# Tile context set to linearised order for the whole two-layer trunk kernel

A Trainium2 kernel in Tile, reviewed for correctness before it was run.

## The reference

~~~python
import jax, jax.numpy as jnp
from jax import lax
import numpy as np
D_MODEL = 1024
BATCH = 1
SEQ = 512
DEPTH = 2
N_A_LAYERS = DEPTH // 2
N_B_LAYERS = DEPTH - N_A_LAYERS
FOX_HEADS = 16
FOX_HEAD_DIM = D_MODEL // FOX_HEADS
FOX_WIDTH = FOX_HEADS * FOX_HEAD_DIM
FOX_IN_COLS = 3 * FOX_WIDTH + FOX_HEADS
MLA_HEADS = 8
QK_NOPE_DIM = 128
QK_ROPE_DIM = 64
V_HEAD_DIM = 128
Q_LORA_RANK = 384
KV_LORA_RANK = 256
ROPE_BASE = 10000.0
D_FF = 4 * D_MODEL
Q_BLOCK = 128
EPS = 1e-6
kernel_name = "yoco_fox_mla_hybrid"
def rms_norm(x, g):
    xf = x.astype(jnp.float32)
    y = xf * lax.rsqrt(jnp.mean(xf * xf, axis=-1, keepdims=True) + EPS)
    return (y * g.astype(jnp.float32)).astype(x.dtype)
def sq_relu_mlp(h, w_up, w_down):
    return jnp.square(jax.nn.relu(h @ w_up)) @ w_down
def rope_tables(seq_len, dim):
    inv = 1.0 / (ROPE_BASE ** (jnp.arange(0, dim, 2, dtype=jnp.float32) / dim))
    ang = jnp.arange(seq_len, dtype=jnp.float32)[:, None] * inv[None, :]
    return jnp.cos(ang), jnp.sin(ang)
def apply_rope(t, cos, sin):
    cos = cos.astype(t.dtype)
    sin = sin.astype(t.dtype)
    half = t.shape[-1] // 2
    t1, t2 = t[..., :half], t[..., half:]
    return jnp.concatenate([t1 * cos - t2 * sin, t2 * cos + t1 * sin], axis=-1)
def causal_block_attention(logits_fn, q_parts, v):
    B, S = v.shape[0], v.shape[1]
    nb = S // Q_BLOCK
    blocks = tuple(jnp.moveaxis(t.reshape((B, nb, Q_BLOCK) + t.shape[2:]), 1, 0) for t in q_parts)
    kpos = jnp.arange(S)
    def one_block(args):
        i, qb = args
        logits = logits_fn(qb)
        qpos = i * Q_BLOCK + jnp.arange(Q_BLOCK)
        logits = jnp.where(kpos[None, :] <= qpos[:, None], logits, -jnp.inf)
        p = jax.nn.softmax(logits, axis=-1).astype(v.dtype)
        return jnp.einsum('bhqk,bkhd->bqhd', p, v)
    out = lax.map(one_block, (jnp.arange(nb), blocks))
    return jnp.moveaxis(out, 0, 1).reshape((B, S) + out.shape[3:])
def fox_mixer(h, w_in, b_f, w_out):
    B, S, _ = h.shape
    proj = h @ w_in
    q = proj[..., :FOX_WIDTH].reshape(B, S, FOX_HEADS, FOX_HEAD_DIM)
    k = proj[..., FOX_WIDTH:2 * FOX_WIDTH].reshape(B, S, FOX_HEADS, FOX_HEAD_DIM)
    v = proj[..., 2 * FOX_WIDTH:3 * FOX_WIDTH].reshape(B, S, FOX_HEADS, FOX_HEAD_DIM)
    f_logit = proj[..., 3 * FOX_WIDTH:].astype(jnp.float32) + b_f.astype(jnp.float32)
    cum = jnp.cumsum(jax.nn.log_sigmoid(f_logit), axis=1)
    c_keys = jnp.transpose(cum, (0, 2, 1))
    scale = FOX_HEAD_DIM ** -0.5
    def logits_fn(qb):
        q_blk, c_blk = qb
        s = jnp.einsum('bqhd,bkhd->bhqk', q_blk, k, preferred_element_type=jnp.float32) * scale
        return s + jnp.transpose(c_blk, (0, 2, 1))[..., None] - c_keys[:, :, None, :]
    ctx = causal_block_attention(logits_fn, (q, cum), v)
    return ctx.reshape(B, S, FOX_WIDTH) @ w_out
def mla_shared_kv(stream, kv_norm_g, w_kv_a, kv_a_norm_g, w_kv_b, cos, sin):
    B, S, _ = stream.shape
    src = rms_norm(stream, kv_norm_g)
    kv_a = src @ w_kv_a
    c_kv = rms_norm(kv_a[..., :KV_LORA_RANK], kv_a_norm_g)
    k_rope = apply_rope(kv_a[..., KV_LORA_RANK:], cos, sin)
    kv_b = (c_kv @ w_kv_b).reshape(B, S, MLA_HEADS, QK_NOPE_DIM + V_HEAD_DIM)
    k_nope = kv_b[..., :QK_NOPE_DIM]
    v = kv_b[..., QK_NOPE_DIM:]
    return k_nope, k_rope, v
def mla_mixer(h, w_q_a, q_a_norm_g, w_q_b, w_out, k_nope, k_rope, v, cos, sin):
    B, S, _ = h.shape
    c_q = rms_norm(h @ w_q_a, q_a_norm_g)
    q = (c_q @ w_q_b).reshape(B, S, MLA_HEADS, QK_NOPE_DIM + QK_ROPE_DIM)
    q_nope = q[..., :QK_NOPE_DIM]
    q_rope = apply_rope(q[..., QK_NOPE_DIM:], cos[:, None, :], sin[:, None, :])
    scale = (QK_NOPE_DIM + QK_ROPE_DIM) ** -0.5
    def logits_fn(qb):
        qn, qr = qb
        s = jnp.einsum('bqhd,bkhd->bhqk', qn, k_nope, preferred_element_type=jnp.float32)
        s = s + jnp.einsum('bqhr,bkr->bhqk', qr, k_rope, preferred_element_type=jnp.float32)
        return s * scale
    ctx = causal_block_attention(logits_fn, (q_nope, q_rope), v)
    return ctx.reshape(B, S, MLA_HEADS * V_HEAD_DIM) @ w_out
def setup_inputs(seed: int = 0) -> dict:
    key = jax.random.key(seed)
    ks = jax.random.split(key, 24)
    def w(k, shape, fan_in):
        return jax.random.normal(k, shape, jnp.float32) * (fan_in ** -0.5)
    def gain(k, shape):
        return 1.0 + 0.02 * jax.random.normal(k, shape, jnp.float32)
    return {
        "x": jax.random.normal(ks[0], (BATCH, SEQ, D_MODEL), jnp.float32),
        "norm_mix_g": gain(ks[1], (DEPTH, D_MODEL)),
        "norm_ffn_g": gain(ks[2], (DEPTH, D_MODEL)),
        "fox_w_in": w(ks[3], (N_A_LAYERS, D_MODEL, FOX_IN_COLS), D_MODEL),
        "fox_b_f": 1.0 + 0.1 * jax.random.normal(ks[4], (N_A_LAYERS, FOX_HEADS), jnp.float32),
        "fox_w_out": w(ks[5], (N_A_LAYERS, FOX_WIDTH, D_MODEL), FOX_WIDTH),
        "kv_norm_g": gain(ks[6], (D_MODEL,)),
        "mla_w_kv_a": w(ks[7], (D_MODEL, KV_LORA_RANK + QK_ROPE_DIM), D_MODEL),
        "mla_kv_a_norm_g": gain(ks[8], (KV_LORA_RANK,)),
        "mla_w_kv_b": w(ks[9], (KV_LORA_RANK, MLA_HEADS * (QK_NOPE_DIM + V_HEAD_DIM)), KV_LORA_RANK),
        "mla_w_q_a": w(ks[10], (N_B_LAYERS, D_MODEL, Q_LORA_RANK), D_MODEL),
        "mla_q_a_norm_g": gain(ks[11], (N_B_LAYERS, Q_LORA_RANK)),
        "mla_w_q_b": w(ks[12], (N_B_LAYERS, Q_LORA_RANK, MLA_HEADS * (QK_NOPE_DIM + QK_ROPE_DIM)), Q_LORA_RANK),
        "mla_w_out": w(ks[13], (N_B_LAYERS, MLA_HEADS * V_HEAD_DIM, D_MODEL), MLA_HEADS * V_HEAD_DIM),
        "ffn_w_up": w(ks[14], (DEPTH, D_MODEL, D_FF), D_MODEL),
        "ffn_w_down": w(ks[15], (DEPTH, D_FF, D_MODEL), D_FF),
        "final_norm_g": gain(ks[16], (D_MODEL,)),
    }
def reference(x, norm_mix_g, norm_ffn_g, fox_w_in, fox_b_f, fox_w_out, kv_norm_g,
              mla_w_kv_a, mla_kv_a_norm_g, mla_w_kv_b, mla_w_q_a, mla_q_a_norm_g,
              mla_w_q_b, mla_w_out, ffn_w_up, ffn_w_down, final_norm_g):
    S = x.shape[1]
    cos, sin = rope_tables(S, QK_ROPE_DIM)
    k_nope = k_rope = v_shared = None
    for layer in range(DEPTH):
        h = rms_norm(x, norm_mix_g[layer])
        if layer < N_A_LAYERS:
            x = x + fox_mixer(h, fox_w_in[layer], fox_b_f[layer], fox_w_out[layer])
        else:
            b = layer - N_A_LAYERS
            x = x + mla_mixer(h, mla_w_q_a[b], mla_q_a_norm_g[b], mla_w_q_b[b], mla_w_out[b],
                              k_nope, k_rope, v_shared, cos, sin)
        x = x + sq_relu_mlp(rms_norm(x, norm_ffn_g[layer]), ffn_w_up[layer], ffn_w_down[layer])
        if layer == N_A_LAYERS - 1:
            k_nope, k_rope, v_shared = mla_shared_kv(x, kv_norm_g, mla_w_kv_a, mla_kv_a_norm_g,
                                                     mla_w_kv_b, cos, sin)
    return rms_norm(x, final_norm_g)
_drawn_inputs = setup_inputs
def setup_inputs(seed=0):
    import zlib
    import numpy as np
    out = dict(_drawn_inputs(seed))
    spreads = {}
    factors = {'norm_mix_g': 3.684,
     'kv_norm_g': 8.0,
     'mla_kv_a_norm_g': 8.0,
     'mla_q_a_norm_g': 8.0,
     'final_norm_g': 2.848}
    for name, (base, spread) in spreads.items():
        noise = np.random.default_rng([zlib.crc32(name.encode()), seed]).standard_normal(out[name].shape)
        drawn = base * np.exp(spread * noise) if base else spread * noise
        out[name] = __import__('jax').numpy.asarray(drawn.astype(out[name].dtype))
    for name, factor in factors.items():
        out[name] = (out[name] * factor).astype(out[name].dtype)
    return out
~~~

## The kernel before

This version passed the check below.

Parts that the change does not touch are left out, as marked.

~~~python
import math
from contextlib import ExitStack
import numpy as np
import concourse.bass as bass
import concourse.tile as tile
from concourse import mybir
from concourse._compat import with_exitstack
from concourse.masks import make_identity
F32 = mybir.dt.float32
F32R = mybir.dt.float32r
I32 = mybir.dt.int32
AF = mybir.ActivationFunctionType
ALU = mybir.AluOpType
P = 128
D = 1024
S = 512
NB = S // P
KD = D // P
FH = 16
FHD = 64
MH = 8
NOPE = 128
ROPE = 64
KVR = 256
QR = 384
DFF = 4096
EPS = 1e-6
QK_SCALES = (FHD**-0.5, 1.0)
SKEW = 3
# ... lines 30 to 33 left out
RSQRT_BITS = 0x5F3759DF
MASK = -3.0e38
HALF = 512
CHUNKS = (2, 2, 2, 1)
PRODUCTS = (("p1", "A11", "B11"), ("q5", "S1", "T1"), ("p6", "S2", "T2"), ("x3", "S4", "B22"), ("q7", "S3", "T3"), ("x2", "A12", "B21"), ("x4", "A22", "T4"))
STRAIGHT = {"x2": (0, 0), "x3": (0, 1), "x4": (1, 0)}
KORDER = (4, 5, 6, 7, 0, 1, 2, 3)
# ... lines 41 to 48 left out
GCOL, NG = gain_columns()
# ... lines 50 to 62 left out
PIECES = pieces()
APART = [i for n in ("fo", "mo") for i in [j for j, p in enumerate(PIECES) if p[0] == n][3:5]]
OFFS = np.concatenate([[0], np.cumsum([P * w for _, w in PIECES])]).tolist()
DOWN = OFFS[-1]
@with_exitstack
def trunk(ctx: ExitStack, tc: tile.TileContext, xT, wts, gains, fing, rope, out):
    nc = tc.nc
    const = ctx.enter_context(tc.tile_pool(name="const", bufs=1))
    wpool = ctx.enter_context(tc.tile_pool(name="wpool", bufs=3))
    rp = ctx.enter_context(tc.tile_pool(name="rp", bufs=RP1))
    tp_ = ctx.enter_context(tc.tile_pool(name="tmp", bufs=8))
    small = ctx.enter_context(tc.tile_pool(name="small", bufs=4))
    keep = ctx.enter_context(tc.tile_pool(name="keep", bufs=1, space=bass.MemoryType.DRAM))
    uid = [0]
    psum = {}
    def stage(name, **tags):
# ... lines 79 to 81 left out
        psum["pool"] = psum["stack"].enter_context(
            tc.tile_pool(name=f"ps_{name}", bufs=1, space=bass.MemoryType.PSUM, reuse_waits="tile")
# ... lines 84 to 88 left out
    def bank(tag, shape=(P, S)):
        return psum["pool"].tile(list(shape), F32, tag=tag, name=nm(tag), bufs=psum["tags"][tag])
    def rt(shape=(P, S)):
        return rp.tile(list(shape), F32R, tag="r", name=nm("r"))
    def tt(shape=(P, S)):
        return tp_.tile(list(shape), F32, tag="t", name=nm("t"))
# ... lines 95 to 98 left out
    gsb = const.tile([P, NG], F32, name="gsb")
    nc.scalar.dma_start(gsb, gains)
    ident = const.tile([P, P], F32, name="ident")
    make_identity(nc, ident)
    ones = const.tile([P, 1], F32, name="ones")
    nc.vector.memset(ones, 1.0)
    warm = const.tile([P, 1], F32, name="warm")
    nc.scalar.copy(warm, ones)
    maskz = const.tile([P, S], F32, name="maskz")
# ... lines 108 to 121 left out
    def emit_piece(n):
        name, w = PIECES[n]
        raw = wpool.tile([P, 1024], F32, tag="raw", name=nm("raw"), bufs=2)
# ... lines 125 to 131 left out
        hi = wpool.tile([P, 1024], F32R, tag="whi", name=nm("whi"))
        lo = wpool.tile([P, 1024], F32R, tag="wlo", name=nm("wlo"))
# ... lines 134 to 144 left out
    AHEAD = 1
# ... lines 146 to 181 left out
    def rstd_of(acc, dim, mult=1.0, tag="tp"):
        nb = acc.shape[-1] // P
        ss = bank(tag, (P, nb))
        for tb in range(nb):
            mm(ss[:, tb : tb + 1], acc[:, tb * P : (tb + 1) * P], ones, start=True, stop=True)
        return rsqrt_mean(ss, dim, mult)
    def rsqrt_mean(ss, dim, mult=1.0, alone=False):
        nb = ss.shape[-1]
        v, y, a = (small.tile([P, nb], F32, tag=f"rs{j}", name=nm("rs")) for j in range(3))
# ... lines 191 to 205 left out
    def along_tokens(r):
        nb = r.shape[-1]
        rb = bank("tp", (P, nb * P))
        for tb in range(nb):
            mm(rb[:, tb * P : (tb + 1) * P], r[:, tb : tb + 1].to_broadcast([P, P]), ident, start=True, stop=True)
        return rb
    def rstd_tile(r):
        rb = along_tokens(r)
        t = small.tile([P, S], F32, tag="rstd", name=nm("rstd"), bufs=2)
# ... lines 215 to 239 left out
    def soft_step(scs, n, biases):
        m, rs, r = (small.tile([P, 2], F32, tag=f"sm{j}", name=nm("sm"), bufs=4) for j in range(3))
# ... lines 242 to 262 left out
    def attention(pairs, apool, start, scores, values, fill, per_step, out_gen):
        bufs = {}
        def turn(st, e):
            p, i, Ls = st
            if (p, e) not in bufs:
                bufs[p, e] = [apool.tile([P, 13, P], F32R, tag=t, name=nm(t), bufs=3) for t in ("pth", "ptl")]
# ... lines 269 to 304 left out
    with ExitStack() as fx:
        vpool = fx.enter_context(tc.tile_pool(name="fox_v", bufs=12))
        apool = fx.enter_context(tc.tile_pool(name="fox_a", bufs=2))
        dpool = fx.enter_context(tc.tile_pool(name="fox_d", bufs=1, space=bass.MemoryType.DRAM))
# ... lines 309 to 342 left out
        def value_parts(q, tb, src):
            vt = vpool.tile([P, 4, 2, FHD], F32R, tag="v", name=nm("v"))
# ... lines 345 to 350 left out
        def forget_sums():
# ... lines 352 to 368 left out
            csc = dpool.tile([FH, S], F32, name="csc")
# ... lines 370 to 372 left out
        for kp in range(4):
            whi, wlo = piece("v")
            for tb in range(NB):
                for k2 in range(2):
                    k = kp * 2 + k2
                    c = slice(k2 * S, (k2 + 1) * S)
                    t = slice(tb * P, (tb + 1) * P)
                    three(accs[tb], whi[:, c], wlo[:, c], h[k][0][:, t], h[k][1][:, t], k == 0, k == KD - 1, flip=True)
            if kp == 0:
                qk[0] = [qk_parts(pp, scale) for pp, scale in zip(qk_ps, QK_SCALES)]
# ... lines 383 to 386 left out
        def v4_gen(q):
            ws = [piece("v4"), piece("v4")]
            for tb in range(NB):
                pp = bank("acc")[:, :256]
                t = slice(tb * P, (tb + 1) * P)
                for k in range(KD):
                    whi, wlo = ws[k // 4]
                    c = slice(k % 4 * 256, k % 4 * 256 + 256)
                    three(pp, whi[:, c], wlo[:, c], h[k][0][:, t], h[k][1][:, t], k == 0, k == KD - 1, flip=True)
                    if k == 3:
                        yield 6
# ... lines 398 to 400 left out
        def start(p):
            if p:
                fill.until(("qk", p))
            for q in (p, p + 1):
                if q < FH // 2 and q not in nbs:
                    nb = apool.tile([P, 2, S], F32, tag="nb", name=nm("nb"))
                    nc.sync.dma_start(nb, csc[2 * q : 2 * q + 2, :].partition_broadcast(P))
                    nbs[q] = nb
        def scores(p, i):
# ... lines 410 to 412 left out
            scs = [bank("sc"), bank("sc")]
            for a, b2, st, sp in ((qh, kh, True, False), (qh, kl, False, False), (ql, kh, False, True)):
                for e in range(2):
                    rows = slice(e * FHD, (e + 1) * FHD)
# ... lines 417 to 460 left out
    def out_proj(name, ctxs, res, outs):
        acc = tt()
        for f in range(KD):
            xf = f32(rt())
            nc.sync.dma_start(xf, res[:, f, :])
            if f < len(outs):
                op, w = outs[f]
                three(op, *w[KD - 1], *ctxs[KD - 1], False, True)
            else:
                op = bank("acc")
# ... lines 471 to 477 left out
    def ffn(acc, layer, tokens, after):
        gname = f"ffn{layer}"
        base = DOWN + layer * DFF * D
        with ExitStack() as fs:
            rawp = fs.enter_context(tc.tile_pool(name="mlp_raw", bufs=8, reuse_waits="tile"))
            sp = fs.enter_context(tc.tile_pool(name="mlp_s", bufs=4, reuse_waits="tile"))
# ... lines 484 to 486 left out
            def up_item(n):
                up = bank("go" if n < 4 * CHUNKS[0] and n % 2 else "up")
                linear(up, piece(gname), h)
                if state_["r2"] is None:
                    rs = rstd_of(acc, D, tag="go")
                    r2 = state_["r2"] = small.tile([P, NB], F32, tag="r2", name=nm("r2"))
                    nc.vector.tensor_tensor(r2, rs, rs, op=ALU.mult)
                hf, at = divmod(n, HALF // P)
                if at == 0:
                    s[hf] = sp.tile([P, HALF // P, S], F32, tag="s", name=nm("s"))
# ... lines 497 to 499 left out
            def raw(hf, a, b):
                if (hf, a, b) not in raws:
                    t = rawp.tile([P, 2, S], F32, tag="q", name=nm("q"))
# ... lines 503 to 528 left out
            def left(hf, kind):
                a11, a12, a21, a22 = (s[hf][:, k::2, t * 256 : (t + 1) * 256] for t in range(2) for k in range(2))
                if kind == "S1":
                    s1[hf] = sp.tile([P, 2, S // 2], F32, tag="s1", name=nm("s1"), bufs=2)
# ... lines 533 to 552 left out
            def down_item(chunk, i, hf):
# ... lines 554 to 568 left out
                for b in range(2):
                    t = slice(b * P, (b + 1) * P)
                    for j in range(2):
                        three(zs[b], whi[j], wlo[j], lhi[:, j, t], llo[:, j, t], begin and j == 0, end and j == 1, flip=True)
                if kept or not end:
                    return
# ... lines 575 to 597 left out
            def plain(hf):
# ... lines 599 to 608 left out
                for tb, o in order:
                    pp = bank("go")
                    t = slice(tb % 2 * P, tb % 2 * P + P)
                    for m in range(4):
                        k, j = divmod(m, 2)
                        lhi, llo = hs[tb // 2, k]
                        three(pp, *ws[k, o][j], lhi[:, j, t], llo[:, j, t], m == 0, m == 3, flip=True)
                    add_to(tb, o, pp)
                    after(tb, o)
# ... lines 618 to 635 left out
    xmid = keep.tile([P, KD, S], F32, name="xmid")
    for k in range(KD):
        nc.sync.dma_start(xmid[:, k, :], x[k])
    xkeep = keep.tile([P, KD, S], F32, name="xkeep")
# ... lines 640 to 661 left out
    rp2 = rpstack.enter_context(tc.tile_pool(name="rp2", bufs=RP2, reuse_waits="tile"))
    def rt2():
        return rp2.tile([P, S], F32R, tag="r2", name=nm("r2"))
    ctxs = []
    with ExitStack() as mx:
        apool = mx.enter_context(tc.tile_pool(name="mla_a", bufs=3))
        cpool = mx.enter_context(tc.tile_pool(name="mla_c", bufs=1))
        cost = cpool.tile([P, S], F32, name="cost")
        sint = cpool.tile([P, S], F32, name="sint")
# ... lines 671 to 713 left out
                        rs = rstd_of(acc, D)
                    elif q == 1:
                        rstd = rstd_tile(rs)
                        kv_t = [evac(t) for t in six[:2]]
                        kv_acc = squares(kv_t)
                    elif q == 2:
                        krh, krl = roped(evac(six[2]))
                    elif q == 3:
                        rs = rstd_of(kv_acc, KVR)
                        q_t.append(evac(six[3]))
                    elif q == 4:
                        ckv = normed(kv_t, rstd_tile(rs), "kva")
                        q_t.append(evac(six[4]))
                    else:
                        q_t.append(evac(six[5]))
        q_acc = squares(q_t)
        scale = float((NOPE + ROPE) ** -0.5)
        vh, kn, qn, qr = {}, {}, {}, {}
        def v_gen(half):
            whi, wlo = piece("kvb_v")
            for tb in range(NB):
                vp = bank("acc")
                t = slice(tb * P, (tb + 1) * P)
                for k in range(2):
                    c = slice(k * S, (k + 1) * S)
                    three(vp, whi[:, c], wlo[:, c], ckv[k][0][:, t], ckv[k][1][:, t], k == 0, k == 1, flip=True)
                vh[half, tb] = split(vp)
                yield 6
        def kn_gen(half):
            w = piece("kvb_n")
            for hd in range(4):
                kp_ = bank("acc")
                linear(kp_, w, ckv, nk=2, at=hd * 2 * P)
                kn[half * 4 + hd] = split(kp_)
                yield 6
        def q_gen(p):
            qp = bank("acc")
            linear(qp, piece("qb_r"), cq, nk=3)
            qr[p] = roped(qp)
            yield 9
            qw = piece("qb_n")
            for e in range(2):
                qp = bank("acc")
                linear(qp, qw, cq, nk=3, at=e * 3 * P)
                qn[2 * p + e] = split(qp)
                yield 9
        def scores(p, i):
            n = (i + 1) * P
            q = slice(i * P, n)
            scs = [bank("sc"), bank("sc")]
            qrh, qrl = qr[p]
            for e in range(2):
                a, b2 = qn[2 * p + e], kn[2 * p + e]
                three(scs[e][:, :n], a[0][:, q], a[1][:, q], b2[0][:, :n], b2[1][:, :n], True, False)
            for a, b2, sp in ((qrh, krh, False), (qrh, krl, False), (qrl, krh, True)):
                for e in range(2):
                    rows = slice(e * ROPE, (e + 1) * ROPE)
                    mm(scs[e][:, :n], a[rows, q], b2[rows, :n], start=False, stop=sp)
            return scs, n, [maskz[:, S - n :]] * 2
        def values(p, e, pth, ptl):
            hd = 2 * p + e
            cx = bank("tp")
            for j in range(NB):
                c = slice((hd % 4) * P, (hd % 4 + 1) * P)
                wh, wl = (v[:, c] for v in vh[hd // 4, j])
                mv = slice(4 * j, 3 * j + 4)
                three(cx[:, j * P :], wh, wl, pth[:, mv, :], ptl[:, mv, :], j == 0, j == NB - 1)
            ctxs.append(split(cx, rt2(), rt()))
        outs = []
        fill = Filler()
        fill.add("v0", v_gen(0))
        fill.add("kn0", kn_gen(0))
        fill.add("q0", q_gen(0))
        fill.add("q1", q_gen(1))
        fill.add("kn1", kn_gen(1))
        fill.add("q2", q_gen(2))
        fill.add("v1", v_gen(1))
        fill.add("q3", q_gen(3))
        def out_gen(tags):
            return out_begin("mo", tags, outs, lambda: len(ctxs), lambda k: ctxs[k])
        fill.add("out", out_gen(["acc"] * 3))
        fill.run(6)
        rs = rstd_of(q_acc, QR, scale)
        fill.until("v0")
        cq = normed(q_t, rstd_tile(rs), "qa")
        fill.until("q0")
        attention(MH // 2, apool, lambda p: fill.until(f"q{p}"), scores, values, fill, FILL2, out_gen)
        fill.until("out2")
    x = []
    acc = out_proj("mo", ctxs, xkeep, outs)
    rpstack.close()
    stage("mlp1", up=1, go=3, keep=4)
    xtok = [[f32(rt()) for _ in range(2)] for _ in range(NB)]
    fpool = ctx.enter_context(tc.tile_pool(name="fin", bufs=1, reuse_waits="tile"))
    gfin = fpool.tile([P, D], F32, name="gfin")
    nc.scalar.dma_start(gfin, fing.partition_broadcast(P))
    sums = fpool.tile([P, 2, NB], F32, name="sums")
    def finish(tb, o):
        junk = tt()
        nc.scalar.activation(out=junk, in_=xtok[tb][o], func=AF.Square, accum_out=sums[:, o, tb : tb + 1])
        if o:
            return
        ss = small.tile([P, 1], F32, tag="ss", name=nm("ss"))
        nc.vector.tensor_tensor(ss, sums[:, 0, tb : tb + 1], sums[:, 1, tb : tb + 1], op=ALU.add)
        rs = rsqrt_mean(ss, D, alone=True)
        for oh in (1, 0):
            t = tt()
            nc.vector.scalar_tensor_tensor(out=t, in0=xtok[tb][oh], scalar=rs, in1=gfin[:, oh * S : (oh + 1) * S], op0=ALU.mult, op1=ALU.mult)
            q = (nc.sync, nc.scalar)[oh]
            q.dma_start(out[tb * P : (tb + 1) * P, oh * S : (oh + 1) * S], t)
    for tb in range(NB):
        for o in range(2):
            pp = bank("go")
            for j in range(4):
                nc.tensor.transpose(pp[:, j * P : (j + 1) * P], x[4 * o + j][:, tb * P : (tb + 1) * P], ident)
            nc.scalar.copy(xtok[tb][o], pp)
    ffn(acc, 1, xtok, finish)
    psum["stack"].close()
    assert state["next"] == len(PIECES)
def _blk(w, cols):
    a = w[:, cols]
    return a.reshape(a.shape[0] // P, P, a.shape[1]).transpose(1, 0, 2)
def _cols(w, lo, n):
    return _blk(w, slice(lo, lo + n))
def _pack(i):
    W = FH * FHD
    parts = []
    fw = i["fox_w_in"][0]
    parts.append(_cols(fw, 3 * W, FH))
    parts += [_cols(fw, 0, P), _cols(fw, W, P)]
    b = _cols(fw, 2 * W, S)
    parts += [b[:, 2 * kp : 2 * kp + 2] for kp in range(4)]
    for p in range(1, 8):
        for q in range(2):
            if V4_BEFORE[q] == p:
                b = _cols(fw, 2 * W + (q + 2) * 256, 256)
                parts += [b[:, :4], b[:, 4:]]
        parts += [_cols(fw, p * P, P), _cols(fw, W + p * P, P)]
    parts += [_cols(i["fox_w_out"][0], f * P, P) for f in range(8)]
    def up(layer):
        return [_cols(i["ffn_w_up"][layer], f * P, P) for f in range(DFF // P)]
    def down(layer):
        w = i["ffn_w_down"][layer].reshape(DFF // HALF, 2, 2, P, 2, S)
        return [w[hf, :, a, :, b].transpose(1, 0, 2) for hf in range(DFF // HALF) for a in range(2) for b in range(2)]
    parts += up(0)
    ka = i["mla_w_kv_a"]
    r = _cols(ka, KVR, ROPE)
    six = [_cols(ka, 0, P), _cols(ka, P, P), np.concatenate([r, r], axis=2)]
    six += [_cols(i["mla_w_q_a"][0], b * P, P) for b in range(3)]
    for part in range(2):
        ks = list(KORDER[4 * part : 4 * part + 4])
        parts += [np.concatenate([six[2 * n][:, ks], six[2 * n + 1][:, ks]], axis=1) for n in range(3)]
    kb = i["mla_w_kv_b"].reshape(KVR, MH, 2, NOPE)
    v = kb[:, :, 1].reshape(KVR, MH * NOPE)
    qb = i["mla_w_q_b"][0].reshape(QR, MH, NOPE + ROPE)
    vs = [_cols(v, half * S, S) for half in range(2)]
    ns = [np.concatenate([_blk(kb[:, h, 0], slice(None)) for h in range(4 * half, 4 * half + 4)], axis=1) for half in range(2)]
    qs = []
    for p in range(4):
        qs.append(_blk(qb[:, 2 * p : 2 * p + 2, NOPE:].reshape(QR, 2 * ROPE), slice(None)))
        qs.append(np.concatenate([_blk(qb[:, 2 * p + e, :NOPE], slice(None)) for e in range(2)], axis=1))
    parts += [vs[0], ns[0]] + qs[:4] + [ns[1]] + qs[4:6] + [vs[1]] + qs[6:]
    parts += [_cols(i["mla_w_out"][0], f * P, P) for f in range(8)]
    parts += up(1)
    assert [x.size // P for x in parts] == [w for _, w in PIECES]
    parts += down(0) + down(1)
    return np.concatenate([np.ascontiguousarray(x).reshape(-1) for x in parts])
def _gains(i):
    out = np.zeros((P, NG), np.float32)
    def put(name, vec):
        c, w = GCOL[name]
        out[:, c : c + w] = vec.reshape(w, P).T
    put("mix0", i["norm_mix_g"][0])
    put("mix1", i["norm_mix_g"][1])
    put("ffn0", i["norm_ffn_g"][0])
    put("ffn1", i["norm_ffn_g"][1])
    put("kv", i["kv_norm_g"])
    put("kva", i["mla_kv_a_norm_g"])
    put("qa", i["mla_q_a_norm_g"][0])
    out[:FH, GCOL["bf"][0]] = i["fox_b_f"][0]
    return out
def _rope():
    inv = (np.float32(1.0) / np.float32(10000.0) ** (np.arange(0, ROPE, 2, dtype=np.float32) / np.float32(ROPE))).astype(np.float32)
    ang = np.arange(S, dtype=np.float32)[None, :] * inv[:, None]
    c, s = np.cos(ang), np.sin(ang)
    return np.stack([np.concatenate([c, c, c, c]), np.concatenate([-s, s, -s, s])]).astype(np.float32)
def kernel(**inputs):
    import concourse.bacc as _bacc
    from concourse.bass_utils import run_bass_kernel_spmd as _run
    i = {k: np.asarray(v) for k, v in inputs.items()}
    arrays = {
        "xT": np.ascontiguousarray(i["x"][0].T.reshape(KD, P, S).transpose(1, 0, 2)),
        "wts": _pack(i),
        "gains": _gains(i),
        "fing": np.ascontiguousarray(i["final_norm_g"].reshape(1, D)),
        "rope": _rope(),
    }
    nc = _bacc.Bacc("TRN2", target_bir_lowering=False, num_devices=1)
    args = [nc.dram_tensor(n, a.shape, mybir.dt.from_np(a.dtype), kind="ExternalInput").ap() for n, a in arrays.items()]
    args.append(nc.dram_tensor("out", (S, D), F32, kind="ExternalOutput").ap())
    with tile.TileContext(nc) as tc:
        trunk(tc, *args)
    r = _run(nc, [arrays], core_ids=[0])
    return np.ascontiguousarray(r.results[0]["out"])[None]
~~~

## The change

The kernel runs the full two-layer trunk (forgetting attention, MLA with shared KV, two squared-ReLU MLPs) in one Tile context, with split fp32r matmuls and hand-interleaved filler work. This version asks the Tile context to keep the instructions in the order in which the code traces them instead of letting the scheduler reorder by priority. The arithmetic, layouts, pools and buffer counts stay as they were, so the hand-written interleaving decides the order on every engine.

~~~diff
--- before.py
+++ after.py
@@ -910,8 +910,8 @@
     }
     nc = _bacc.Bacc("TRN2", target_bir_lowering=False, num_devices=1)
     args = [nc.dram_tensor(n, a.shape, mybir.dt.from_np(a.dtype), kind="ExternalInput").ap() for n, a in arrays.items()]
     args.append(nc.dram_tensor("out", (S, D), F32, kind="ExternalOutput").ap())
-    with tile.TileContext(nc) as tc:
+    with tile.TileContext(nc, linearize=True) as tc:
         trunk(tc, *args)
     r = _run(nc, [arrays], core_ids=[0])
     return np.ascontiguousarray(r.results[0]["out"])[None]
~~~

## The check

The check is the build for the chip, then a run in the instruction-level simulator with its race detector on. The run must end, and the outputs must be finite and agree with the reference within bounds. The ways it can end:

A. it passes
B. a data race: two accesses to the same memory (SBUF, PSUM or DRAM) that nothing orders, a PSUM bank conflict among them
C. a semaphore race: a wait that different increments can meet, or an increment or clear that is not ordered with a wait and can change what the wait sees
D. deadlock or hang: instructions wait on each other for ever, whether the build finds the cycle, the simulator stops, or the run times out
E. NaN or inf turns up in an output or on the way
F. wrong values: finite, but they differ from the reference by more than the check allows
G. a read of memory that was never written or still holds another tile's data, or an access out of bounds
H. the build refuses the kernel: no space, an operand or instruction that the hardware rules do not allow, or a check of the builder such as low-precision accumulation
I. the chip stops the program with an error

## The review, before the run

The only edit is `tile.TileContext(nc, linearize=True)`. Shapes, packing, gains, masks, PSUM start/stop flags and dtypes match a version that passed.

**Checked and judged safe**
- Numerics: the same instructions run on the same operands. The order within each accumulation group was already fixed by tile dependencies.
- Races: Tile still derives every semaphore from tile accesses. Added order can only remove overlap, so PSUM bank sharing and the DRAM round trips (`csc`, `xmid`, `xkeep`) are no weaker than before.
- Uninitialised reads: in program order every read already follows its write.
- Space: pools and `bufs` are unchanged. The sum of pool sizes does not depend on instruction order.

**What changes: slots**
A tile takes its slot at its first write. If no slot of its tag is free, that write waits for a release.

With reordering, later ready work can pass the blocked write and free the slot. With a fixed order, nothing after the blocked write can be placed. A release that depends on a later-traced instruction then never comes. The kernel is therefore safe only if no tag is oversubscribed at any point of the traced order.

**Weight pieces (least trust)**
`hi` and `lo` take tags `whi`/`wlo` in `wpool`, which has `bufs=3`. `AHEAD = 1` suggests that taking piece n also emits piece n+1.

In `v4_gen`, `ws = [piece("v4"), piece("v4")]` holds two pieces and emits a third. That is exactly three, and the slot reused belongs to an already finished piece. It is safe.

The output projection is tighter:
- `out_gen(["acc"] * 3)` begins three outputs. A second batch, awaited by `fill.until("out2")`, appears to begin two more.
- `APART` selects projection pieces 3 and 4 (`[3:5]`), apparently to hold them outside the three slots. Pieces 0, 1 and 2 then fill all three `whi` slots.
- Their last use is in `out_proj`: `three(op, *w[KD - 1], *ctxs[KD - 1], False, True)`. This is traced after `fill.until("out2")`.
- Taking piece 4 inside "out2" would emit piece 5, an ordinary `whi` tile and the fourth claimant.
- Its first write needs piece 0's slot, which is released by the f = 0 matmul traced later.

The reordering scheduler parks piece 5's split and proceeds to f = 0. A linear order cannot. The same pattern would occur for "fo" in layer 0, so it would show early. The body of `piece` is not shown, so a guard against this cannot be excluded.

**Other tags near the limit**
- `rt` (`RP1` slots of 2 KiB) holds `krh`/`krl`, and probably the split outputs `vh`, `kn`, `qn`, `qr`, plus the low ctx halves. If so, full `vh` and `kn` alone are 32 tiles, and two pairs of q add 12. Filler generators run ahead of attention, so the traced-order peak can exceed a pool tuned under reordering.
- `pth`/`ptl` have `bufs=3` for two heads per pair. Tile (p+1, 1) needs tile (p, 0)'s slot, so `values(p, 0)` must be traced first. `SKEW = 3` makes that depend on hidden lines.
- `nb` has two slots, and `start(p)` writes pair p+1 into pair p-1's slot. This is safe only if the last use of pair p-1's bias is traced before `start(p)`.
- Fox `v` has 12 slots for 16 tiles. The last four need an earlier quarter's `values` traced first.
- `xtok` takes eight `rt` tiles, written in allocation order through three `go` banks. Each bank is evacuated before its reuse, so the banks are fine. The `rt` count depends on `RP1`.

These are several independent places where a kernel tuned around slot waits need only once trace a write ahead of the release it needs. The builder would then report a slot deadlock. The kernel passes only if every tag fits in traced order.

Chances: A 22%, B 1%, C 1%, D 68%, E 1%, F 1%, G 1%, H 4%, I 1%.

Forecast: D

## The result

The version deadlocked.

~~~text
DeadlockException: Deadlock detected!
Tile whi601_2634 (needed by I-2636, InstTensorCopy from kernel.py::142) is waiting for a slot of tag 'whi' of pool 'wpool' (bufs=3); all of that tag's slots are held by whi484_2182, whi512_2290, whi516_2297.
If the tiles on a line above must be live at the same time, raise bufs= for their tag or give some of them another tag.
  line 914, in kernel: with tile.TileContext(nc, linearize=True) as tc:
~~~

## Why

**The fault.** The one changed line is `with tile.TileContext(nc, linearize=True) as tc:`. It conflicts with weight tiles whose uses are spread far apart in the code and which share three slots.

**Waiter and holders.** Line 142 is among the left-out lines 134 to 144, which follow these lines of `emit_piece`:
- `hi = wpool.tile([P, 1024], F32R, tag="whi", name=nm("whi"))`
- the matching `lo` line

The blocked instruction is thus the copy that first writes a new `hi` tile. The holders `whi484`, `whi512` and `whi516` carry lower numbers than `whi601`. If `nm` counts upward, as `uid = [0]` suggests, they were created earlier in the code.

A tile is released only after all its accessors. With the order fixed, everything traced before the copy has been placed. So each of the three holders must still have an accessor traced after it. The copy waits for a slot, the slot waits for those later accessors, and they may not overtake the copy. In the passing version the scheduler could place them first.

**Which tiles.** Numbers narrow this down.
- The tool gives tile 2634 and instruction 2636, which fits one shared counter: `hi`, `lo`, copy.
- From `whi512` to `whi516` there are four names. `wlo`, one other tile, `raw` and `whi` fill them.
- The ids 2290 to 2297 leave room for the rest of one piece's split, one tile, and the next piece's `raw` and load. They leave no room for a projection's 24 matmuls.

So two pieces were emitted almost back to back, with one extra tile between them, probably a bank. `v4_gen` does not fit, because `ws = [piece("v4"), piece("v4")]` names no bank between its two calls.

The output projection fits. `out_gen(["acc"] * 3)` begins three outputs. Their last weight blocks are read in `out_proj`, by `three(op, *w[KD - 1], *ctxs[KD - 1], False, True)`, so all three whole pieces stay live. `APART` picks pieces 3 and 4, apparently for other tags. With `AHEAD = 1`, taking piece 4 would emit piece 5 under `whi`: the fourth claimant of three slots, traced before `out_proj`.

**Repair.** No repaired version is shown. The smallest supported one is to drop `linearize=True`, which restores the version that passed. That removes the cause, since later readers may again go ahead of the blocked copy.

A possible repair keeps the flag and either raises `bufs` of `wpool` or moves the first write of that piece behind the `out_proj` matmuls. This is not run, and whether the space is there is not shown. `wlo` has the same three slots and would need the same care. Pack layout, gains, rope tables and PSUM tags play no part in the message.

**Not settled.**
- Which layer's projection this is. The "fo" pieces come first in the code if both layers use the same helper.
- The bodies of `piece`, `emit_piece` and `out_begin`.
- Whether other tags (`r`, `pth`, `nb`) would block next. The tool names one waiter only.
- The exact meaning of `linearize`, which is inferred from its name and from the two outcomes.

## On a chip

The builder raises the exception while it assigns slots, so no program exists to run on a chip. The fault can therefore do no harm there beyond the missing kernel. This rests on the tool message.

## The review in hindsight

The review was right, and its least-trusted place is the one the tool names. The deciding step was the count over `whi`. Pieces 0, 1 and 2 fill all three slots until `three(op, *w[KD - 1], *ctxs[KD - 1], False, True)`. An ordinary piece emitted inside "out2" would then be "the fourth claimant", with its first write traced before `out_proj`.

The message matches in tag, pool, slot count and number of holders. The review also said openly that a guard in the body of `piece` could not be excluded.

Its further suspects (`rt`, `pth`/`ptl`, `nb`, the fox `v` tiles) are not named by the tool. With the order fixed, those of their writes traced before the blocked copy found slots; the build shows nothing about those traced after it.

## What to carry to other kernels

Before fixing the instruction order of a Tile kernel, walk each tag in code order. At each new first write, count the tiles already written whose last access, read or write, comes at that instruction or later in the code, and compare that count with `bufs`. A kernel that passes under a reordering scheduler may depend on later readers overtaking a blocked write. Look first at tiles fetched one step ahead and at operands whose final use is deferred to a later function.
